# A change to a kernel

A Trainium2 kernel in raw Bass. Each change is traced through the code before it is run; then its result is given, and at the end why.

## The inputs

From the reference program:

~~~python
D_MODEL = 1024
BATCH = 1
SEQ = 512
DEPTH = 2
HEAD_DIM = 64
GROUP_HEADS = 4
GROUP_WIDTH = GROUP_HEADS * HEAD_DIM
N_GROUPS = 4
MIX_WIDTH = N_GROUPS * GROUP_WIDTH
BLOCK = 128
NEG_INF = -1e30
FOX_H = GROUP_HEADS
FOX_BIAS_INIT = 3.0
MLA_H = GROUP_HEADS
MLA_Q_RANK = D_MODEL // 4
MLA_KV_RANK = D_MODEL // 8
MLA_NOPE = HEAD_DIM
MLA_ROPE = HEAD_DIM // 2
MLA_V = HEAD_DIM
ROPE_THETA = 10000.0
SB_H = GROUP_HEADS
SWA_H = GROUP_HEADS
SWA_KV_H = 2
WINDOW = 128
D_FF = ((8 * D_MODEL + 767) // 768) * 256
ALPHA = (2.0 * DEPTH) ** 0.25
BETA = (8.0 * DEPTH) ** -0.25
SPLIT_SIZES = (
    FOX_H * HEAD_DIM, FOX_H * HEAD_DIM, FOX_H * HEAD_DIM, FOX_H,
    MLA_Q_RANK, MLA_KV_RANK, MLA_ROPE,
    SB_H * HEAD_DIM, SB_H * HEAD_DIM, SB_H * HEAD_DIM,
    SWA_H * HEAD_DIM, SWA_KV_H * HEAD_DIM, SWA_KV_H * HEAD_DIM,
)
IN_WIDTH = sum(SPLIT_SIZES)
MIX_WIDTH_2 = D_MODEL
DA_WIDTH = MIX_WIDTH_2 // 2
SC_WIDTH = MIX_WIDTH_2 // 4
DA_HEAD_DIM = 64
Q_BLOCK = 128
def setup_inputs(seed=0):
    out = dict(first_inputs(seed))
    for name, value in second_inputs(seed + 1).items():
        if name != "x":
            out[name + "_2"] = value
    return out
def setup_inputs(seed=0):
    import zlib
    import numpy as np
    out = dict(_drawn_inputs(seed))
    spreads = {}
    factors = {'fox_b_f': 26.392,
     'mla_g_q': 8.0,
     'mla_g_kv': 4.183,
     'swa_sinks': 3.68,
     'mix_g': 2.832,
     'ffn1_norm_2': 4.28,
     'lam_k1_2': 5.857,
     'lam_k2_2': 8.0,
     'subln_gain_2': 20.45,
     'lru_conv_b_2': 13.626,
     'lru_ba_2': 170.939,
     'lru_bx_2': 64.0,
     'ffn2_norm_2': 6.345,
     'final_norm_2': 21.102,
     'mix_norm_2': 3.077,
     'lru_wa_2': 3.109}
    for name, (base, spread) in spreads.items():
        noise = np.random.default_rng([zlib.crc32(name.encode()), seed]).standard_normal(out[name].shape)
        drawn = base * np.exp(spread * noise) if base else spread * noise
        out[name] = __import__('jax').numpy.asarray(drawn.astype(out[name].dtype))
    for name, factor in factors.items():
        out[name] = (out[name] * factor).astype(out[name].dtype)
    return out
~~~

## The kernel

This version passes the check below. Parts that the changes do not touch are left out, as marked.

~~~python
from contextlib import ExitStack, contextmanager
import math
import numpy as np
import concourse.bass as bass
from concourse import mybir
F32 = mybir.dt.float32
F32R = mybir.dt.float32r
ALU = mybir.AluOpType
ACT = mybir.ActivationFunctionType
AX = mybir.AxisListType
P = 128
D = 1024
S = 512
DEPTH = 2
HD = 64
DC = D // P
TT = S // P
# ... lines 18 to 23 left out
SLOTS = 4
# ... lines 25 to 54 left out
class Signal:
# ... lines 56 to 65 left out
        for key in mine:
# ... lines 67 to 70 left out
    def done(self, key, n=1):
        assert key not in self.events, (self.name, key)
        self.total += n
        self.events[key] = [self.total, {}]
        self.open[-1].append(key)
        self.counts.found[self.name] = self.events
        return self.sem, n
    def number(self, key, rounds=None):
# ... lines 79 to 83 left out
        for name, (each, total) in loops.items():
            value = value + each * (here[name] if name in here else total - 1 if rounds is None else rounds)
        return value
    def after(self, key, rounds=None):
        return self.sem, self.number(key, rounds)
    def before(self, key):
        return self.sem, self.number(key) - self.credit
    def carried(self, first, again):
# ... lines 92 to 94 left out
        (start, _), (later, loops) = known[self.name][first], known[self.name][again]
        name, _, i = self.counts.loops[-1]
        each = loops[name][0]
        assert later == start + each, (self.name, first, again)
# ... lines 99 to 105 left out
def build(nc, t, known):
    counts = Counts(known)
    loop = counts.loop
    with ExitStack() as ctx:
        def sb(name, shape, dt=F32):
            return ctx.enter_context(nc.sbuf_tensor(name, shape, dt))
        def overlay(*entries):
            with ExitStack() as scope:
                return [scope.enter_context(nc.sbuf_tensor(*entry)) for entry in entries]
        counts.signals = []
        def signal(name, credit=0):
            s = Signal(counts, ctx.enter_context(nc.semaphore(name)), name, credit)
            counts.signals.append(s)
            return s
        resid = sb("resid", [P, DC, S])
        raw = sb("raw", [P, SLOTS, UNIT])
        w_hi = sb("w_hi", [P, SLOTS, UNIT], F32R)
        w_lo = sb("w_lo", [P, SLOTS, UNIT], F32R)
        ident = sb("ident", [P, P])
        ident_r = sb("ident_r", [P, P], F32R)
        mask_r = sb("mask_r", [P, P], F32R)
        strict_r = sb("strict_r", [P, P], F32R)
        ones = sb("ones", [P, P])
        zero = sb("zero", [P, 1])
        par1 = sb("par1", [P, N1])
# ... lines 131 to 143 stand in the diff
        h_hi, h_lo = overlay(("h_hi", [P, FC, S], F32R), ("h_lo", [P, FC, S], F32R))
        (qmix, fox_k, fox_v, sb_k, sw_v, swa_k, cq, mla_q, mla_k, mla_v, rope, alibi,
         lat_hi, lat_lo) = overlay(
            ("qmix", [P, DC, S], F32), ("fox_k", [P, 2, S], F32), ("fox_v", [P, TT, 256], F32),
            ("sb_k", [P, 2, S], F32), ("sw_v", [P, TT, 384], F32), ("swa_k", [P, S], F32),
            ("cq", [P, 3, S], F32),
            ("mla_q", [P, 4, S], F32), ("mla_k", [P, 4, S], F32), ("mla_v", [P, TT, 256], F32),
            ("rope", [P, 4, S], F32), ("alibi", [P, 4, 256], F32R),
            ("lat_hi", [P, 3, S], F32R), ("lat_lo", [P, 3, S], F32R))
        (mix2, da_k, da_v, sc_c, sc_x, sc_b, lru_x, lru_g, xr, gate_r, gate_i, lru_a, lru_w, t5_hi, t5_lo) = overlay(
            ("mix2", [P, DC, S], F32), ("da_k", [P, 4, S], F32), ("da_v", [P, TT, S], F32),
# ... lines 155 to 159 left out
        _, mix_hi, mix_lo = overlay(("mix2_again", [P, DC, S], F32), ("mix_hi", [P, DC, S], F32R),
                                    ("mix_lo", [P, DC, S], F32R))
        bucket_of, rel, rel_far, rel_rows, rel_hi, rel_lo, bucket_r, t5_row = overlay(
# ... lines 163 to 165 left out
        sb("place_of_h", [P, 2 * FC * S])
# ... lines 167 to 171 left out
        def as_r(ap):
            return ap.bitcast(F32R)
        raw_in = [signal(f"raw_in{u}") for u in range(SLOTS)]
        const_in = signal("const_in")
# ... lines 176 to 181 stand in the diff
        hi_split = signal("hi_split")
        w_split = signal("w_split", SLOTS)
        w_used = signal("w_used", SLOTS)
        sums = signal("sums")
        scores_ready = signal("scores_ready")
        turned = signal("turned")
        a_read = signal("a_read", 2)
        s_read = signal("s_read", 4)
        x_hi = signal("x_hi")
        squared = signal("squared")
        rooted = signal("rooted")
        affine = signal("affine")
        gated = signal("gated")
        act_step = signal("act_step")
        v_read = signal("v_read", 2)
        x_lo = signal("x_lo")
        value = signal("value")
        centered = signal("centered")
        scaled = signal("scaled")
        diag_ready = signal("diag_ready")
        row_max = signal("row_max")
        probs_ready = signal("probs_ready")
        added = signal("added")
        product = signal("product")
        dve_step = signal("dve_step")
# ... lines 207 to 221 left out
        def _(pool):
            pool.sem_inc(w_split.sem, SLOTS)
# ... lines 224 to 236 left out
        def _(pe):
# ... lines 238 to 240 left out
            def v_bank(key):
                pe.wait_ge(*v_read.before(key))
                return bank_v[v_read.slot(key, 2)]
# ... lines 244 to 265 left out
            def project_rows(tag, n_units, cols):
                per = DC // n_units
                banks = [a_bank((tag, 0)), v_bank((tag, 1)), a_bank((tag, 2)), v_bank((tag, 3))]
                for n in range(n_units):
                    u = unit((tag, "unit", n))
                    for tile in range(TT):
# ... lines 272 to 276 left out
                        if n == n_units - 1 and tile < TT - 1:
                            mm.then_inc(*sums.done((tag, tile)))
                    mm.then_inc(*w_used.done((tag, "unit", n)))
            def token_sums(key, source, n=0, bank=stat_bank):
                for tile in range(TT):
# ... lines 282 to 284 left out
            def spread(tag, groups=1):
                for g in range(groups):
                    pe.wait_ge(*diag_ready.after((tag, g)))
                    pe.matmul(bank_s[g][:, :], ones[:, :], diag[:, g * TT:(g + 1) * TT, :], start=True, stop=True
# ... lines 289 to 299 left out
            def variance(tag):
                for c in range(0, DC, 2):
                    pe.wait_ge(*added.after((tag, "pair", c)))
                    token_sums((tag, "pair", c), squares[:, c, :], c // 2 * TT)
                spread(tag)
            def down(tag):
                for c in range(DC):
                    key = (tag, "down", c)
                    b = v_bank(key)
# ... lines 309 to 319 left out
            def ffn(tag, split, stats=None):
                for k in range(2):
# ... lines 322 to 324 left out
                    project((tag, "up0", k), v_bank)
                    if stats and k == 0:
                        spread(stats[0])
                with loop(pe, tag, FC // 2 - 1):
                    for k in range(2):
                        project((tag, "gate", k), a_bank)
                        project((tag, "up", k), v_bank)
                down(tag)
            def turn(key, source, n):
                pe.wait_ge(*probs_ready.after(key))
                b = a_bank(key)
# ... lines 336 to 342 stand in the diff
                    if lag <= n < len(items) + lag:
                        turn_item(n - lag)
                    if n > lag and items[n - lag - 1][1] == TT - 1:
                        finish(items[n - lag - 1][0])
                    if extra:
                        extra(n)
            heads = [(h, i) for h in range(4) for i in range(TT)]
            def values(tag, h, v, pt, rows, banded=False):
                pe.wait_ge(*a_read.after((tag, h, TT - 1)))
                b = v_bank((tag, "out", h))
                for j in range(TT):
# ... lines 354 to 357 left out
            def half(n):
                return slice(n * HD, (n + 1) * HD)
            def fox():
                def scores(item):
# ... lines 362 to 365 left out
                    pe.matmul(b[:, 0:n], qmix[r, c, cut], fox_k[r, c, 0:n], start=True, stop=True)
                    pe.matmul(b[:, 0:n], aug_q[:, h, cut], aug_k[:, 0:n], start=False, stop=True, skip_group_check=True)
                    pe.matmul(b[:, i * P:n], ident_r[:, :], mask_r[:, :], start=False, stop=True,
                              skip_group_check=True).then_inc(*scores_ready.done(key))
                pe.wait_ge(*act_step.after("aug"))
                pe.wait_ge(*dve_step.after("aug"))
                attend(heads, scores, lambda n: turn(("fox", *heads[n]), work[:, n % 4, :], heads[n][1] + 1),
                       lambda h: values("fox", h, lambda j, h: fox_v[:, j, half(h)], probs_t, half(h % 2)))
            def group_sums(tag, n):
                if n == 6:
                    early_sums(tag, added.after((tag, "squares")), cq[:, 0, :])
# ... lines 377 to 380 left out
            def mla():
                def scores(item):
                    h, i = item
                    key = ("mla", h, i)
# ... lines 385 to 389 left out
                attend(heads, scores, lambda n: turn(("mla", *heads[n]), work[:, n % 4, :], heads[n][1] + 1),
                       lambda h: values("mla", h, lambda j, h: mla_v[:, j, half(h)], probs_t, half(h % 2)),
                       lambda n: group_sums("fox", n))
            def swa():
                def scores(item):
# ... lines 395 to 400 left out
                    pe.matmul(b[:, 0:n - lo], qmix[r, 6 + h % 2, cut], swa_k[r, lo:n], start=True, stop=True)
                    pe.matmul(b[:, 0:n - lo], ident_r[:, :], alibi[:, h, 256 - (n - lo):256],
                              start=False, stop=True, skip_group_check=True).then_inc(*scores_ready.done(key))
                attend(heads, scores, lambda n: turn(("swa", *heads[n]), work[:, n % 4, :], min(heads[n][1], 1) + 1),
                       lambda h: values("swa", h, lambda j, h: sw_v[:, j, 256 + h // 2 * HD:256 + (h // 2 + 1) * HD], probs_t,
                                        half(h // 2), banded=True),
                       lambda n: group_sums("stick", n))
            def stick():
                def scores(item):
                    h, i = item
                    key = ("stick", h, i)
                    n, r = (i + 1) * P, half(h % 2)
                    b = s_bank(key)
# ... lines 414 to 422 stand in the diff
                    n, cut = (i + 1) * P, slice(i * P, (i + 1) * P)
                    lo = max(i - 1, 0) * P
                    for m in range(2):
                        key = ("diff", h, i, m)
# ... lines 427 to 433 left out
                attend(heads, scores,
                       lambda n: turn(("diff", *heads[n]), probs2[:, n % 4 * 2, :], heads[n][1] + 1),
                       lambda h: values("diff", h, lambda j, h: da_v[:, j, h * P:(h + 1) * P], probs2_t, slice(0, P)),
                       lambda n: head_sums(n))
            pe.sem_inc(w_used.sem, SLOTS)
# ... lines 439 to 441 left out
            for m in range(8):
                b = (v_bank if m % 2 else a_bank)(("t5", m))
# ... lines 444 to 447 left out
            with loop(pe, "layer1", DEPTH):
                project("kr", v_bank, lambda c: x_lo.carried(("in1", c), ("ln2", c)))
# ... lines 450 to 456 left out
                token_sums(("lat", "sum", 2), mla_q[:, 2, :], TT)
                for n in range(2):
                    project(("fk", n), v_bank)
# ... lines 460 to 463 left out
                for n in range(2):
                    project(("sk", n), v_bank)
                for n in range(2):
                    project(("wq", n), a_bank)
                banks = [a_bank(("sv", 0)), v_bank(("sv", 1)), a_bank(("sv", 2)), v_bank(("sv", 3))]
                first = w_used.slot(("sv", "unit", 0), SLOTS)
                assert first + 3 <= SLOTS
                rows_hi, rows_lo = (w[:, first:first + 3, :].rearrange("p s c -> p (s c)") for w in (w_hi, w_lo))
                for n, chunks in enumerate(((0, 1), (2, 3, 4), (5, 6, 7))):
                    pe.wait_ge(w_split.sem, w_used.number(("sv", "unit", 0)) + n)
                    for tile in range(TT):
# ... lines 475 to 479 left out
                        if n == 2 and tile < TT - 1:
                            mm.then_inc(*sums.done(("sv", tile)))
                    if n == 1:
                        mm.then_inc(*w_used.done(("sv", "unit", 0)))
                    if n == 2:
                        mm.then_inc(*w_used.done(("sv", "units"), 2))
# ... lines 486 to 524 left out
            with loop(pe, "layer2", DEPTH):
# ... lines 526 to 544 left out
                pe.wait_ge(*par_in.after("tables2"))
# ... lines 546 to 570 left out
        def _(act):
# ... lines 572 to 581 left out
            def copy_bank(key, ready, out, rows=slice(0, P), n=S, func=ACT.Copy, **kw):
                act.wait_ge(*ready.after(key))
                act.activation(out, a_bank(key)[rows, 0:n], func, **kw).then_inc(*a_read.done(key))
# ... lines 585 to 589 left out
            def early_squares(tag, n, source):
                if n == 4:
                    act.wait_ge(*v_read.after((tag, "out", 3)))
# ... lines 593 to 596 left out
            def keep_sums(key, g):
                act.wait_ge(*sums.after((key, "sum")))
                act.activation(small[:, g * TT:(g + 1) * TT], a_bank(key)[:, 0:TT], ACT.Copy).then_inc(*a_read.done(key))
# ... lines 600 to 622 left out
            def ffn(tag):
                def hidden(k, at, gate, up, h):
# ... lines 625 to 627 left out
                    act.wait_ge(*v_read.after((tag, up, k)))
# ... lines 629 to 655 left out
            def keep_turned(tag, n, pt, blocks):
                h, i = heads[n]
                key = (tag, h, i)
                if i == 0 and h >= 2:
                    act.wait_ge(*sums.after((tag, "out", h - 2)))
                act.wait_ge(*turned.after(key))
                lo = i + 1 - blocks
                act.activation(pt[:, h % 2, lo:i + 1, i * P:(i + 1) * P],
                               a_bank(key)[:, 0:blocks * P].rearrange("p (j q) -> p j q", q=P), ACT.Copy
                               ).then_inc(*a_read.done(key))
            heads = [(h, i) for h in range(4) for i in range(TT)]
            def softmax(tag, width, blocks, before=None, source=None):
                for n in range(len(heads) + 3):
                    if n < len(heads):
                        exp_item((tag, *heads[n]), work[:, n % 4, :], width(heads[n][1]), n)
                    if n >= 3:
                        keep_turned(tag, n - 3, probs_t, blocks(heads[n - 3][1]))
                    if before:
                        early_squares(before, n, source)
            act.sem_inc(a_read.sem, 2)
            act.sem_inc(s_read.sem, 4)
# ... lines 677 to 683 left out
            for m in range(0, 8, 2):
                copy_bank(("t5", m), sums, t5_row[:, m, :], n=T5W)
            act.wait_ge(*a_read.after(("t5", 6)))
            act.wait_ge(*v_read.after(("t5", 7)))
            act.dma_start(t5_dram.rearrange("m q w -> q m w"), t5_row[:, :, :]).then_inc(*t5_out.done("rows", 16))
            for c in range(DC):
                act.wait_ge(*x_in[c].after("x"))
                split_hi("in1", c, resid[:, c, :])
            act.wait_ge(*const_in.after("strict"))
# ... lines 693 to 698 stand in the diff
                act.dma_start(rope[:, :, :], t["rope"]).then_inc(*par_in.done("rope", 16))
                act.dma_start(mla_v[:, :, :], t["alibi"]).then_inc(*par_in.done("tables1", 16))
                for n in range(3):
                    copy_bank(("c", n), w_used, cq[:, n, :])
                    act.wait_ge(*a_read.after(("c", n)))
                    square(("lat", n), cq[:, n, :], mla_q[:, n, :])
                for n in range(2):
                    copy_bank(("fq", n), w_used, qmix[:, n, :], scale=HD ** -0.5)
                act.wait_ge(*par_in.after("tables1"))
                act.activation(alibi[:, :, :], mla_v[:, :, :], ACT.Copy).then_inc(*act_step.done("alibi_r"))
# ... lines 709 to 711 left out
                act.activation(f[:, 1, :], f[:, 0, :], ACT.Abs).then_inc(*act_step.done("f_abs"))
                act.wait_ge(*act_step.after("f_abs"))
                act.activation(f[:, 1, :], f[:, 1, :], ACT.Exp, scale=-1.0).then_inc(*act_step.done("f_exp"))
                act.wait_ge(*act_step.after("f_exp"))
                act.activation(f[:, 1, :], f[:, 1, :], ACT.Ln, bias=ones[0:4, 0:1]).then_inc(*act_step.done("f_ln"))
                rows_bank = lambda tag, tile, out, n: copy_bank((tag, tile), sums, out, n=n)
                for tile in (0, 2):
                    rows_bank("fv", tile, fox_v[:, tile, :], 256)
                for n in range(3):
                    act.wait_ge(*value.after(("lat", n)))
# ... lines 722 to 736 stand in the diff
                    k = len(tiles)
                    act.wait_ge(*(sums.after(("uv", n)) if n < 2 else w_used.after("ukv")))
                    act.activation(mla_v[:, tiles[0]:tiles[0] + k, :],
                                   a_bank(("uv", n))[:, 0:k * 256].rearrange("p (t c) -> p t c", t=k),
                                   ACT.Copy).then_inc(*a_read.done(("uv", n)))
                causal = lambda i: (i + 1) * P
                softmax("fox", causal, lambda i: i + 1)
# ... lines 744 to 760 stand in the diff
                act.wait_ge(*a_read.after("stick"))
                early_squares("swa", 4, qmix[:, 6:8, :])
                keep_sums("swa", 3)
                root("mixnorm", 4)
                apply_norm("mixnorm", 4, 2, xn_hi)
# ... lines 766 to 773 stand in the diff
                ffn_scaled("ffn1", "rms1")
                gained("rms2", C2["mix"], lambda c: act.wait_ge(*v_read.after(("ffn1", "down", c))))
                root("rms2", 1)
                act.dma_start(lru_w[:, :, :], t["lru_w"][l]).then_inc(*par_in.done("lru_w", 16))
                t5 = da_v[:, :, :].rearrange("p t c -> p (t c)").rearrange("p (m k) -> p m k", k=256)
                act.dma_start(t5, t["t5_skewed"]).then_inc(*par_in.done("tables2", 16))
                for n in range(2):
                    copy_bank(("lg", n), w_used, lru_g[:, n, :])
                for n in range(2):
                    copy_bank(("scc", n), w_used, sc_c[:, n, :])
                for n in range(2):
                    act.wait_ge(*value.after(("lg", n)))
                    act.activation(lru_g[:, n, :], lru_g[:, n, :], ACT.Gelu_apprx_tanh).then_inc(*act_step.done(("gelu", n)))
                for n in range(2):
                    copy_bank(("scb", n), w_used, sc_b[:, n, :])
                act.wait_ge(*par_in.after("tables2"))
                act.activation(t5_hi[:, :, :], t5, ACT.Copy).then_inc(*act_step.done("t5_hi"))
                lam = par2[:, C2["lam"]:C2["lam"] + 2]
                act.activation(small[:, 96:98], lam, ACT.Abs).then_inc(*act_step.done("lam_abs"))
                act.wait_ge(*act_step.after("lam_abs"))
                act.activation(small[:, 98:100], small[:, 96:98], ACT.Exp, scale=-1.0).then_inc(*act_step.done("lam_exp"))
                act.wait_ge(*sums.after("lam_sums"))
                act.activation(small[:, 66:68], stat_bank[:, 0:2], ACT.Exp).then_inc(*act_step.done("lam_sums"))
                for n in range(4):
                    copy_bank(("q2", n), w_used, mix2[:, n, :])
                for c in range(2):
                    for name, dest, column in (("r", gate_r, "ba"), ("i", gate_i, "bx")):
                        copy_bank(("gate", name, c), sums, dest[:, c, :], func=ACT.Sigmoid,
                                  bias=par2[:, C2[column] + c:C2[column] + c + 1])
                act.wait_ge(*a_read.after(("gate", "i", 1)))
                act.wait_ge(*dve_step.after("s8"))
                for c in range(2):
                    act.activation(lru_a[:, c, :], gate_r[:, c, :], ACT.Exp, scale=small[:, 104 + c:105 + c]
                                   ).then_inc(*act_step.done(("lru_a", c)))
                    act.activation(gate_r[:, c, :], gate_r[:, c, :], ACT.Tanh, scale=small[:, 102 + c:103 + c]
                                   ).then_inc(*act_step.done(("tanh", c)))
                for c in range(2):
                    act.wait_ge(*dve_step.after(("mult2", c)))
                    act.activation(gate_r[:, c, :], gate_r[:, c, :], ACT.Sqrt).then_inc(*act_step.done(("mult", c)))
                act.wait_ge(*dve_step.after("t5_lo"))
                for tile in (0, 2):
                    copy_bank(("v2", tile), sums, da_v[:, tile, :], scale=small[:, tile:tile + 1])
                for n in range(len(heads) + 3):
# ... lines 817 to 820 left out
                    if n >= 3:
                        keep_turned("diff", n - 3, probs2_t, heads[n - 3][1] + 1)
                    h = n // 4 - 2
                    if h in (0, 1) and n % 4 == 0:
                        act.wait_ge(*v_read.after(("diff", "out", h)))
# ... lines 826 to 828 left out
                for h in (2, 3):
                    act.wait_ge(*v_read.after(("diff", "out", h)))
                    square(("subln", h), mix2[:, h, :], work[:, h, :])
                root("subln", 4)
                apply_norm("subln", 4, 1, mix_hi)
                for c in range(4, DC):
                    act.wait_ge(*dve_step.after(("mix2", c)))
# ... lines 836 to 844 stand in the diff
        def _(dve):
            def v_bank(key):
                return bank_v[v_read.slot(key, 2)]
            def step(ins, key):
# ... lines 849 to 854 left out
            def diagonals(tag, groups, column):
                for g in range(groups):
                    for tile in range(TT):
                        j = g * TT + tile
                        ins = dve.tensor_scalar(diag[:, j, :], ident[:, :], small[:, column + j:column + j + 1],
                                                None, ALU.mult)
                    ins.then_inc(*diag_ready.done((tag, g)))
            def inverse_root(tag, groups, n, eps, source=stat_bank):
                dve.tensor_scalar(small[:, 0:groups * TT], source[:, 0:groups * TT], 1.0 / n, eps,
# ... lines 864 to 867 left out
            def inverse(tag, groups):
                dve.wait_ge(*rooted.after(tag))
                step(dve.reciprocal(small[:, 0:groups * TT], small[:, 16:16 + groups * TT]), (tag, "rstd"))
# ... lines 871 to 894 left out
            def factor(tag):
# ... lines 896 to 898 left out
                step(dve.tensor_copy(scale_by[:, :], bank_s[0][:, :]), (tag, "factor"))
            def gained_lo(tag, column, c):
                dve.wait_ge(*x_hi.after((tag, c)))
                dve.scalar_tensor_tensor(out=xn_lo[:, c, :], in0=resid[:, c, :], scalar=par2[:, column + c:column + c + 1],
# ... lines 903 to 905 left out
            def times_factor(out, signalled, ready, source=None):
                dve.wait_ge(*ready)
                dve.tensor_tensor(out, out if source is None else source, scale_by[:, :], ALU.mult).then_inc(*signalled)
# ... lines 909 to 933 left out
            def ffn(tag):
                def hidden(k, at, gate, up, h):
                    dve.wait_ge(*a_read.after((tag, gate, k)))
                    dve.wait_ge(*w_used.after((tag, up, k)))
                    dve.tensor_tensor(work[:, 2 + k, :], work[:, k, :], v_bank((tag, up, k))[:, :], ALU.mult
                                      ).then_inc(*v_read.done((tag, up, k)))
# ... lines 940 to 949 left out
            def ffn_scaled(tag, stats):
                factor(stats)
                def hidden(k, at, gate, up, h):
# ... lines 953 to 955 left out
                    dve.wait_ge(*v_read.after((tag, up, k)))
# ... lines 957 to 965 left out
            def down(tag, first, second, swap, after_chunk=None):
                for c in range(DC):
# ... lines 968 to 977 left out
                    ins.then_inc(*v_read.done(key))
                    if after_chunk:
                        after_chunk(c)
            def keep(key, ready, out, rows=slice(0, P), n=S):
                dve.wait_ge(*ready.after(key))
                dve.tensor_copy(out, v_bank(key)[rows, 0:n]).then_inc(*v_read.done(key))
# ... lines 984 to 1013 left out
            dve.sem_inc(v_read.sem, 2)
# ... lines 1015 to 1028 left out
            for m in range(1, 8, 2):
                keep(("t5", m), sums, t5_row[:, m, :], n=T5W)
# ... lines 1031 to 1033 left out
            dve.wait_ge(*act_step.after("strict_r"))
            with loop(dve, "layer1", DEPTH):
                dve.wait_ge(*par_in.after("tables1"))
                dve.wait_ge(*w_used.after("kr"))
                b = v_bank("kr")
# ... lines 1039 to 1042 left out
                dve.tensor_tensor(work[64:96, 3, :], b[32:64, :], rope[32:64, 3, :], ALU.mult
                                  ).then_inc(*v_read.done("kr"))
                dve.wait_ge(*v_read.after("kr"))
# ... lines 1046 to 1051 left out
                dve.tensor_scalar(small[:, 0:TT], stat_bank[:, 0:TT], 1.0 / 256, 1e-6, ALU.mult, ALU.add)
                dve.tensor_scalar(small[:, TT:2 * TT], stat_bank[:, TT:2 * TT], 1.0 / P, 1e-6, ALU.mult, ALU.add
                                  ).then_inc(*dve_step.done(("lat", "var")))
                inverse("lat", 2)
                for n in range(2):
                    keep(("fk", n), w_used, fox_k[:, n, :])
# ... lines 1058 to 1062 left out
                dve.wait_ge(*act_step.after("f_ln"))
# ... lines 1064 to 1066 left out
                step(dve.tensor_tensor_scan(work[0:4, 3, :], work[0:4, 0, :], work[0:4, 2, :], 0.0,
                                            ALU.mult, ALU.add), "cum0")
                dve.tensor_copy(cum[0:4, :], work[0:4, 3, :]).then_inc(*dve_step.done("cum"))
                for tile in (1, 3):
                    dve.wait_ge(*(sums.after(("fv", 1)) if tile == 1 else w_used.after(("fv", "unit", 1))))
# ... lines 1072 to 1085 stand in the diff
                step(dve.tensor_tensor(work[0:4, 3, :], cum[0:4, :], work[0:4, 2, :], ALU.subtract), "cum_lo")
                one_hot = ident[0:4, 0:4].unsqueeze(2).to_broadcast([4, 4, S])
                for r, part in ((0, 2), (64, 3)):
                    dve.tensor_scalar(aug_k[r:r + 4, :], cum[0:4, :], 0.0, 1.0, ALU.mult, ALU.add)
# ... lines 1090 to 1095 stand in the diff
                    b = v_bank(key)
                    dve.tensor_scalar(mla_q[0:HD, h, :], b[0:HD, :], 96.0 ** -0.5, None, ALU.mult
                                      ).then_inc(*dve_step.done(("q_plain", h)))
                    dve.tensor_tensor(mla_q[64:96, h, :], b[64:96, :], rope[64:96, 0, :], ALU.mult
                                      ).then_inc(*v_read.done(key))
                dve.wait_ge(*w_used.after("uq"))
                b = v_bank(("uq", 4))
# ... lines 1103 to 1105 left out
                ins.then_inc(*v_read.done(("uq", 4)))
                dve.wait_ge(*v_read.after(("uq", 4)))
                for h in range(4):
                    dve.tensor_tensor(mla_q[64:96, h, :], mla_q[64:96, h, :], work[64:96, h, :], ALU.add
                                      ).then_inc(*dve_step.done(("mla_q", h)))
# ... lines 1111 to 1129 stand in the diff
                softmax("swa", lambda i: min(i + 1, 2) * P + 1, lambda h: (half(h // 2), qmix[half(h // 2), 6 + h % 2, :]),
                        "stick")
                early_add("swa")
                dve.wait_ge(*a_read.after("swa"))
                inverse_root("mixnorm", 4, 256, 1e-6, small)
                apply_norm("mixnorm", 4, 2, lambda c: qmix[:, c, :], lambda c: col(par1, C1, "mix_g", c), xn_hi, xn_lo)
                for c in range(DC):
                    dve.wait_ge(*w_used.after(("wo", c)))
                    dve.scalar_tensor_tensor(out=resid[:, c, :], in0=resid[:, c, :], scalar=ALPHA,
                                             in1=v_bank(("wo", c))[:, :], op0=ALU.mult, op1=ALU.add
                                             ).then_inc(*v_read.done(("wo", c)))
                    sum_chunks("ln1", c, v_read.after(("wo", c)))
                norm_ln("ln1", True)
# ... lines 1143 to 1149 stand in the diff
                ffn_scaled("ffn1", "rms1")
                down("ffn1", 1.0, 0.5, True, lambda c: gained_lo("rms2", C2["mix"], c))
                for m, (q, k) in enumerate((("lq1", "lk1"), ("lq2", "lk2"))):
                    ins = dve.tensor_tensor(small[0:HD, 64 + m:65 + m], par2[0:HD, C2[q]:C2[q] + 1],
                                            par2[0:HD, C2[k]:C2[k] + 1], ALU.mult)
# ... lines 1155 to 1158 left out
                for n in range(2):
                    times_factor(lru_x[:, n, :], v_read.done(("lx", n)), w_used.after(("lx", n)), v_bank(("lx", n))[:, :])
                dve.wait_ge(*v_read.after(("lx", 1)))
                for c in range(2):
                    w = lambda k: par2[:, C2["lru_w"] + 2 * k + c:C2["lru_w"] + 2 * k + c + 1]
                    step(dve.tensor_scalar(xr[:, c, :], lru_x[:, c, :], w(3), col(par2, C2, "lru_b", c),
# ... lines 1165 to 1169 left out
                for n in range(2):
                    key = ("scx", n)
                    times_factor(sc_c[:, n, :], dve_step.done(("scc", n)), a_read.after(("scc", n)))
                    times_factor(sc_x[:, n, :], v_read.done(key), w_used.after(key), v_bank(key)[:, :])
                    dve.wait_ge(*dve_step.after(("scc", n)))
                    dve.wait_ge(*v_read.after(key))
                    step(dve.tensor_tensor(sc_x[:, n, :], sc_c[:, n, :], sc_x[:, n, :], ALU.mult), ("sc", n))
                for c in range(2):
                    w = lambda k: par2[:, C2["sc_w"] + 2 * k + c:C2["sc_w"] + 2 * k + c + 1]
# ... lines 1179 to 1186 left out
                dve.wait_ge(*act_step.after("t5_hi"))
                t5 = da_v[:, :, :].rearrange("p t c -> p (t c)").rearrange("p (m k) -> p m k", k=256)
                dve.tensor_tensor(t5_lo[:, :, :], t5, t5_hi[:, :, :].bitcast(F32), ALU.subtract).then_inc(*dve_step.done("t5_lo"))
                dve.wait_ge(*act_step.after("lam_exp"))
# ... lines 1191 to 1199 left out
                step(dve.tensor_scalar(s, par2[:, C2["lam"]:C2["lam"] + 2], -1.0, 0.0, ALU.mult, ALU.max), "sp6")
# ... lines 1201 to 1203 left out
                dve.wait_ge(*act_step.after("lam_sums"))
                step(dve.tensor_tensor(small[:, 68:69], small[:, 67:68], small[:, 66:67], ALU.subtract), "lam0")
                dve.tensor_scalar(small[:, 126:127], small[:, 68:69], par2[:, N2:N2 + 1], None, ALU.subtract
# ... lines 1207 to 1209 left out
                for n in range(4):
                    dve.wait_ge(*a_read.after(("q2", n)))
                    dve.scalar_tensor_tensor(out=mix2[:, n, :], in0=mix2[:, n, :], scalar=HD ** -0.5, in1=scale_by[:, :],
                                             op0=ALU.mult, op1=ALU.mult).then_inc(*dve_step.done(("q2", n)))
                for n in range(4):
                    times_factor(da_k[:, n, :], v_read.done(("k2", n)), w_used.after(("k2", n)), v_bank(("k2", n))[:, :])
                for c in range(2):
                    dve.wait_ge(*act_step.after(("tanh", c)))
# ... lines 1218 to 1221 left out
                for c in range(2):
                    step(dve.tensor_tensor(xr[:, c, :], xr[:, c, :], gate_i[:, c, :], ALU.mult), ("ix", c))
                    dve.wait_ge(*act_step.after(("mult", c)))
# ... lines 1225 to 1227 left out
                    dve.wait_ge(*act_step.after(("gelu", c)))
                    dve.tensor_tensor(mix2[:, 6 + c, :], lru_x[:, c, :], lru_g[:, c, :], ALU.mult
                                      ).then_inc(*dve_step.done(("mix2", 6 + c)))
                for tile in (1, 3):
                    dve.wait_ge(*(sums.after(("v2", 1)) if tile == 1 else w_used.after(("v2", "unit", 3))))
                    dve.tensor_scalar(da_v[:, tile, :], v_bank(("v2", tile))[:, :], small[:, tile:tile + 1], None, ALU.mult
                                      ).then_inc(*v_read.done(("v2", tile)))
                for n in range(len(heads) + 5):
# ... lines 1236 to 1254 left out
                    if n >= 5 and heads[n - 5][1] == TT - 1:
                        h = heads[n - 5][0]
                        keep(("diff", "out", h), sums, mix2[:, h, :])
                dve.wait_ge(*a_read.after(("subln", 1)))
                dve.wait_ge(*sums.after((("subln", 3), "sum")))
                step(dve.tensor_copy(small[:, 2 * TT:4 * TT], stat_bank[:, 2 * TT:4 * TT]), ("subln", "sums"))
# ... lines 1261 to 1263 left out
                    split_lo("subln", c, mix2[:, c, :], mix_hi, mix_lo)
                for c in range(DC):
                    dve.wait_ge(*w_used.after(("wout", c)))
                    dve.tensor_tensor(resid[:, c, :], resid[:, c, :], v_bank(("wout", c))[:, :], ALU.add
# ... lines 1268 to 1274 stand in the diff
                dve.scalar_tensor_tensor(out=resid[:, c, :], in0=resid[:, c, :], scalar=col(par2, C2, "final", c),
                                         in1=scale_by[:, :], op0=ALU.mult, op1=ALU.mult).then_inc(*scaled.done(("final", c)))
    return counts.found
def _cols_unit(w):
    return w.reshape(DC, P, P).transpose(1, 0, 2).reshape(P, UNIT)
# ... lines 1280 to 1293 left out
def _units(a):
# ... lines 1295 to 1297 left out
    for l in range(DEPTH):
        w = a["w_in"][l]
        cut = dict(zip("fq fk fv fg cq ckv kr sq sk sv wq wk wv".split(), np.split(
            w, np.cumsum([256, 256, 256, 4, 256, 128, 32, 256, 256, 256, 256, 128]), axis=1)))
        first = np.zeros((D, P), np.float32)
        first[:, 0:4] = cut["fg"]
        first[:, 32:64] = cut["kr"][:, half_of]
        first[:, 64:96] = cut["kr"]
        wq = cut["wq"].reshape(D, 4, HD)[:, pairs].reshape(D, 256)
        out.append(_cols_unit(first))
# ... lines 1308 to 1311 left out
        out += _proj_units(cut["sq"]) + _proj_units(cut["sk"]) + _proj_units(wq)
        rows = np.concatenate([cut["sv"], cut["wv"]], 1).reshape(DC, P, 384).transpose(1, 0, 2)
        out += list(rows.reshape(P, 3, UNIT).transpose(1, 0, 2)) + _proj_units(cut["wk"])
# ... lines 1315 to 1318 left out
        ukv[:, 0:512] = a["mla_w_ukv"][l].reshape(P, 4, 2, HD).transpose(0, 2, 1, 3).reshape(P, 512)
        out.append(ukv)
        wo = a["w_o"][l].copy()
        wo[768:] = wo[768:].reshape(4, HD, D)[pairs].reshape(256, D)
# ... lines 1323 to 1333 left out
def _parameters(a):
    pairs = [0, 2, 1, 3]
    par1 = np.zeros((DEPTH, P, N1), np.float32)
    par2 = np.zeros((DEPTH + 1, P, N2 + 2), np.float32)
# ... lines 1338 to 1368 left out
    par2[DEPTH] = par2[DEPTH - 1]
    return par1, par2, lru_w
def _tables():
# ... lines 1372 to 1379 left out
    scale = f32(96.0 ** -0.5)
# ... lines 1381 to 1393 left out
def arrays(inputs):
    a = {k: np.asarray(v) for k, v in inputs.items()}
    par1, par2, lru_w = _parameters(a)
# ... lines 1397 to 1399 left out
def program(nc, ins):
    t = {name: nc.dram_tensor(f"in_{name}", a.shape, F32, kind="ExternalInput").ap() for name, a in ins.items()}
    t["out"] = nc.dram_tensor("out_0", (P, DC, S), F32, kind="ExternalOutput").ap()
    rows = nc.dram_tensor("t5_rows", (8, P, T5W), F32, kind="Internal")
# ... lines 1404 to 1419 left out
~~~

## The check

Each version is built for the chip and then run in the instruction-level simulator with its race detector on. The run must end, and the outputs must be finite and agree with the reference within bounds. A version can fail by a data race, a semaphore race, a deadlock, NaN or inf, wrong values, a read of memory that it has not written, or a refusal by the build. The simulator fills memory that was never written with NaN and refuses most reads of bytes that still belong to an earlier tile.

## Change 1, to the kernel above

~~~diff
--- before.py
+++ after.py
@@ -131,13 +131,12 @@
         par2 = sb("par2", [P, N2 + 2])
         small = sb("small", [P, 128])
         cum = sb("cum", [4, S])
-        scale_by = sb("scale_by", [P, S])
-        diag = sb("diag", [P, 4 * TT, P])
+        scale_by, diag = overlay(("scale_by", [P, S], F32), ("diag", [P, 4 * TT, P], F32))
+        aug_k, aug_q = overlay(("aug_k", [P, S], F32R), ("aug_q", [P, 4, S], F32R))
+        sb("place_of_factors", [P, 5 * S])
         work = sb("work", [P, 4, S])
         xn_hi, xn_lo = overlay(("xn_hi", [P, DC, S], F32R), ("xn_lo", [P, DC, S], F32R))
-        probs_t, probs, aug_q, aug_k = overlay(
-            ("probs_t", [P, 2, TT, S], F32), ("probs", [P, 3, S], F32),
-            ("aug_q", [P, 4, S], F32R), ("aug_k", [P, S], F32R))
+        probs_t, probs = overlay(("probs_t", [P, 2, TT, S], F32), ("probs", [P, 4, S], F32))
         probs2_t, probs2 = overlay(("probs2_t", [P, 2, TT, S], F32), ("probs2", [P, 8, S], F32))
         squares, = overlay(("squares", [P, DC, S], F32))
         sb("place_of_xn", [P, 2 * DC * S])
@@ -176,6 +175,7 @@
         rel_in = signal("rel_in")
         x_in = [signal(f"x_in{c}") for c in range(DC)]
         par_in = signal("par_in")
+        par2_in = signal("par2_in")
         t5_out = signal("t5_out")
         out_done = signal("out_done")
         fills = signal("fills")
@@ -336,7 +336,8 @@
                 for j in range(n):
                     mm = pe.transpose(b[:, j * P:(j + 1) * P], source[:, j * P:(j + 1) * P], ident[:, :])
                 mm.then_inc(*turned.done(key))
-            def attend(items, scores, turn_item, finish, extra=None, lag=3):
+            def attend(items, scores, turn_item, finish, extra=None):
+                lag = 3
                 for n in range(len(items) + lag + 1):
                     if n < len(items):
                         scores(items[n])
@@ -414,9 +415,9 @@
                     pe.matmul(b[:, 0:n], qmix[r, 4 + h // 2, i * P:n], sb_k[r, h // 2, 0:n], start=True, stop=True)
                     pe.matmul(b[:, i * P:n], ident_r[:, :], strict_r[:, :], start=False, stop=True,
                               skip_group_check=True).then_inc(*scores_ready.done(key))
-                attend(heads, scores, lambda n: turn(("stick", *heads[n]), probs[:, n % 3, :], heads[n][1] + 1),
+                attend(heads, scores, lambda n: turn(("stick", *heads[n]), probs[:, n % 4, :], heads[n][1] + 1),
                        lambda h: values("stick", h, lambda j, h: sw_v[:, j, half(h)], probs_t, half(h % 2)),
-                       lambda n: group_sums("mla", n), 2)
+                       lambda n: group_sums("mla", n))
             def diff():
                 def scores(item):
                     h, i = item
@@ -693,6 +694,7 @@
             act.activation(ident_r[:, :], ident[:, :], ACT.Copy).then_inc(*act_step.done("ident_r"))
             act.activation(mask_r[:, :], work[:, 0, 0:P], ACT.Copy).then_inc(*act_step.done("mask_r"))
             act.activation(strict_r[:, :], work[:, 0, P:2 * P], ACT.Copy).then_inc(*act_step.done("strict_r"))
+            act.dma_start(par2[:, :], t["par2"][0]).then_inc(*par2_in.done("first", 16))
             with loop(act, "layer1", DEPTH) as l:
                 act.wait_ge(*t5_out.after("rows"))
                 act.dma_start(par1[:, :], t["par1"][l]).then_inc(*par_in.done("par1", 16))
@@ -722,15 +724,15 @@
                     split_hi("lat", n, cq[:, n, :], lat_hi)
                 for n in range(2):
                     copy_bank(("sq", n), w_used, qmix[:, 4 + n, :], scale=HD ** -0.5)
-                for n in range(2):
-                    copy_bank(("wq", n), w_used, qmix[:, 6 + n, :], scale=HD ** -0.5)
-                for tile in (0, 2):
-                    rows_bank("sv", tile, sw_v[:, tile, :], 384)
                 act.wait_ge(*dve_step.after("cum_lo"))
                 for h in range(4):
                     for r, part in ((0, 2), (64, 3)):
                         ins = act.activation(aug_q[r:r + 4, h, :], work[0:4, part, :], ACT.Copy, scale=ident[0:4, h:h + 1])
                 ins.then_inc(*act_step.done("aug"))
+                for n in range(2):
+                    copy_bank(("wq", n), w_used, qmix[:, 6 + n, :], scale=HD ** -0.5)
+                for tile in (0, 2):
+                    rows_bank("sv", tile, sw_v[:, tile, :], 384)
                 for h in range(4):
                     copy_bank(("uk", h), sums, mla_k[0:HD, h, :], rows=slice(0, HD))
                 for n, tiles in enumerate(UV_TILES):
@@ -744,17 +746,17 @@
                 act.wait_ge(*sums.after(("fox", "out", 3)))
                 softmax("mla", causal, lambda i: i + 1, "fox", qmix[:, 0:2, :])
                 act.wait_ge(*sums.after(("mla", "out", 3)))
-                for n in range(len(heads) + 2):
+                for n in range(len(heads) + 3):
                     if n < len(heads):
                         key, w = ("stick", *heads[n]), (heads[n][1] + 1) * P
                         b = bank_s[s_read.slot(key, 4)]
                         act.wait_ge(*scores_ready.after(key))
-                        act.activation(probs[:, n % 3, 0:w], b[:, 0:w], ACT.Sigmoid).then_inc(*act_step.done((*key, "beta")))
+                        act.activation(probs[:, n % 4, 0:w], b[:, 0:w], ACT.Sigmoid).then_inc(*act_step.done((*key, "beta")))
                         if n >= 2:
                             act.wait_ge(*dve_step.after(("stick", *heads[n - 2], "products")))
                         act.activation(work[:, n % 2, 0:w], b[:, 0:w], ACT.Sigmoid, scale=-1.0).then_inc(*s_read.done(key))
-                    if n >= 2:
-                        keep_turned("stick", n - 2, probs_t, heads[n - 2][1] + 1)
+                    if n >= 3:
+                        keep_turned("stick", n - 3, probs_t, heads[n - 3][1] + 1)
                     early_squares("mla", n, qmix[:, 2:4, :])
                 act.wait_ge(*sums.after(("stick", "out", 3)))
                 softmax("swa", lambda i: min(i + 1, 2) * P + 1, lambda i: min(i, 1) + 1, "stick", qmix[:, 4:6, :])
@@ -766,8 +768,7 @@
                 norm_ln("ln1", ("ln1_g", "ln1_b"), True)
                 ffn("ffn")
                 norm_ln("ln2", ("ln2_g", "ln2_b"), True)
-            act.dma_start(par2[:, :], t["par2"][0]).then_inc(*par_in.done("par2", 16))
-            act.wait_ge(*par_in.after("par2"))
+            act.wait_ge(*par2_in.after("first"))
             act.wait_ge(*x_lo.after(("ln2", DC - 1)))
             gained("first", C2["ffn1"], lambda c: None)
             with loop(act, "layer2", DEPTH) as l:
@@ -836,9 +837,9 @@
                     split_hi("subln", c, mix2[:, c, :], mix_hi)
                 gained("rms3", C2["ffn2"], lambda c: act.wait_ge(*v_read.after(("wout", c))))
                 act.wait_ge(*x_lo.after(("rms3", DC - 1)))
-                act.dma_start(par2[:, :], t["par2"][l + 1]).then_inc(*par_in.done("par2_next", 16))
+                act.dma_start(par2[:, :], t["par2"][l + 1]).then_inc(*par2_in.done("next", 16))
                 ffn_scaled("ffn2", "rms3")
-                act.wait_ge(*par_in.after("par2_next"))
+                act.wait_ge(*par2_in.after("next"))
                 gained("next", C2["ffn1"], lambda c: act.wait_ge(*v_read.after(("ffn2", "down", c))))
             root("final", 1)
         @block.vector
@@ -1072,14 +1073,7 @@
                     dve.tensor_copy(fox_v[:, tile, :], v_bank(("fv", tile))[:, 0:256]).then_inc(*v_read.done(("fv", tile)))
                 for n in range(3):
                     split_lo("lat", n, cq[:, n, :], lat_hi, lat_lo)
-                for n in range(2):
-                    keep(("sk", n), w_used, sb_k[:, n, :])
-                for tile in (1, 3):
-                    dve.wait_ge(*(sums.after(("sv", 1)) if tile == 1 else w_used.after(("sv", "units"))))
-                    dve.tensor_copy(sw_v[:, tile, :], v_bank(("sv", tile))[:, 0:384]).then_inc(*v_read.done(("sv", tile)))
-                keep("wk", w_used, swa_k[:, :])
-                dve.wait_ge(*v_read.after("wk"))
-                dve.sem_inc(*v_read.done("skipped"))
+                dve.wait_ge(*dve_step.after("cum"))
                 dve.tensor_copy(as_r(work[0:4, 2, :]), cum[0:4, :]).then_inc(*dve_step.done("cum_hi"))
                 step(dve.tensor_copy(aug_q[:, :, :], zero[:, 0:1].unsqueeze(2).to_broadcast([P, 4, S])), "aug_zero")
                 step(dve.tensor_copy(aug_k[:, :], zero[:, 0:1].to_broadcast([P, S])), "aug_k0")
@@ -1090,6 +1084,14 @@
                     dve.tensor_scalar(aug_k[r + 32:r + 36, :], work[0:4, part, :], -1.0, None, ALU.mult)
                     ins = dve.tensor_copy(aug_q[r + 32:r + 36, :, :], one_hot)
                 ins.then_inc(*dve_step.done("aug"))
+                for n in range(2):
+                    keep(("sk", n), w_used, sb_k[:, n, :])
+                for tile in (1, 3):
+                    dve.wait_ge(*(sums.after(("sv", 1)) if tile == 1 else w_used.after(("sv", "units"))))
+                    dve.tensor_copy(sw_v[:, tile, :], v_bank(("sv", tile))[:, 0:384]).then_inc(*v_read.done(("sv", tile)))
+                keep("wk", w_used, swa_k[:, :])
+                dve.wait_ge(*v_read.after("wk"))
+                dve.sem_inc(*v_read.done("skipped"))
                 for h in range(4):
                     key = ("uq", h)
                     dve.wait_ge(*sums.after(key))
@@ -1111,19 +1113,19 @@
                 causal = lambda i: (i + 1) * P
                 softmax("fox", causal, lambda h: (half(h % 2), qmix[half(h % 2), h // 2, :]))
                 softmax("mla", causal, lambda h: (half(h % 2), qmix[half(h % 2), 2 + h // 2, :]), "fox")
-                for n in range(1, len(heads) + 4):
+                for n in range(1, len(heads) + 5):
                     if n <= len(heads):
                         h, i = heads[n - 1]
                         key, w, k = ("stick", h, i), (i + 1) * P, (n - 1) % 2
-                        tail, beta = work[:, 2 + k, :], probs[:, (n - 1) % 3, :]
+                        tail, beta = work[:, 2 + k, :], probs[:, (n - 1) % 4, :]
                         dve.wait_ge(*s_read.after(key))
                         step(dve.tensor_tensor_scan(tail[:, 0:w][:, ::-1], work[:, k, 0:w][:, ::-1],
                                                     zero[:, 0:1].to_broadcast([P, w]), 1.0, ALU.mult, ALU.add),
                              (*key, "products"))
                         dve.tensor_tensor(beta[:, 0:w - 1], beta[:, 0:w - 1], tail[:, 1:w], ALU.mult
                                           ).then_inc(*probs_ready.done(key))
-                    if n >= 4 and heads[n - 4][1] == TT - 1:
-                        h = heads[n - 4][0]
+                    if n >= 5 and heads[n - 5][1] == TT - 1:
+                        h = heads[n - 5][0]
                         keep(("stick", "out", h), sums, qmix[half(h % 2), 4 + h // 2, :], half(h % 2))
                     if n == 5:
                         early_add("mla")
@@ -1143,7 +1145,7 @@
                 ffn("ffn")
                 down("ffn", ALPHA, 1.0, False, lambda c: sum_chunks("ln2", c, v_read.after(("ffn", "down", c))))
                 norm_ln("ln2", True)
-            dve.wait_ge(*par_in.after("par2"))
+            dve.wait_ge(*par2_in.after("first"))
             for c in range(DC):
                 gained_lo("first", C2["ffn1"], c)
             with loop(dve, "layer2", DEPTH):
@@ -1268,7 +1270,7 @@
                                       ).then_inc(*v_read.done(("wout", c)))
                     gained_lo("rms3", C2["ffn2"], c)
                 ffn_scaled("ffn2", "rms3")
-                dve.wait_ge(*par_in.after("par2_next"))
+                dve.wait_ge(*par2_in.after("next"))
                 down("ffn2", 1.0, 0.5, True, lambda c: gained_lo("next", C2["ffn1"], c))
             factor("final")
             for c in range(DC):
~~~

### Trace

1. Hunks in the diff's order.
 - `scale_by`/`diag` become an overlay sharing bytes with `aug_k`/`aug_q`, covered by `place_of_factors`. `probs` goes from 3 to 4 slots, and the aug tensors leave the xn region.
 - New semaphore `par2_in`.
 - `attend` loses its `lag` argument and uses 3. Stick transposes from `probs[:, n % 4, :]`.
 - The first `par2` load moves ahead of the layer 1 loop.
 - ACT: the `aug_q` writes move ahead of the `wq` and `sv` copies.
 - ACT stick: 4 slots, and `keep_turned` lags by 3.
 - ACT and DVE waits on `par2` use `par2_in`.
 - DVE: the cum/aug block moves ahead of `sk`, `sv`, `wk`, with a new wait on `cum`.
 - DVE stick: 4 slots, output kept at lag 5.

2. Sizes. `scale_by` is 512·4 = 2048 B and `diag` 16·128·4 = 8192 B. `aug_k` is 2048 B and `aug_q` 4·512·4 = 8192 B. `place_of_factors` is 5·512·4 = 10240 B, which equals both pairs. So `aug_k` lies on `scale_by` and `aug_q` on `diag`, with no growth over the former separate tensors. In the xn place (8192 elements), `probs_t` takes 0 to 4096 and `probs` 4096 to 6144. Both fit.

3. Does zeroing `aug_q` overwrite a `diag` that PE still reads? The last earlier use in the layer is the `lat` norm. Its spread reads `diag` groups 0 and 1, and the result scales `cq`. Before the aug block DVE runs `split_lo("lat", n, cq[:, n, :], lat_hi, lat_lo)` for n = 0, 1, 2. That needs ACT's `split_hi("lat", ...)`, issued after `act.wait_ge(*value.after(("lat", n)))`. The body producing `value` is left out, but it is the normalised `cq`, which cannot exist before the spread's matmul. Both groups are therefore consumed before `aug_zero`.

4. Does anything write `diag` or `scale_by` while aug is live? Between the aug writes and fox, DVE does `sk`, `sv`, `wk`, `uq` and the mla_q adds; none of the printed lines touches those two. During fox, mla, stick and swa only `small` and token sums appear. The next `diagonals` belong to `mixnorm`, after DVE has kept the attention outputs, whose matmuls follow fox's scores in PE order. `scale_by` is printed as read in layer 2 only. The second layer 1 trip reaches aug after DVE has consumed the `ln2` results.

5. The moved aug block once came after `dve.wait_ge(*v_read.after("wk"))`. That wait covered xn reads by the projections, since aug stood on xn; those bytes are no longer involved. It also covered completion of `cum`, read by `cum_hi`. The new `dve.wait_ge(*dve_step.after("cum"))` replaces this, which matters because the Trainium skill's Vector page says the drain does not make a same-engine read-after-write safe. The wait on `wk` itself travels with `skipped`, so that increment remains ordered.

6. Work rows. `cum_hi` writes `work[0:4, 2, :]`, read earlier by the `cum0` scan, a signalled step. `cum_lo` writes `work[0:4, 3, :]`, read by the `cum` copy, now waited on. ACT reads parts 2 and 3 after `cum_lo`. Later printed DVE work writes use partitions 64 to 95. ACT next writes `work[:, n % 4, :]` after fox scores, which follow PE's waits on both "aug" keys. ACT writes aug_q rows 0–3 and 64–67; DVE's `one_hot` rows are 32–35 and 96–99, so these are disjoint.

7. Can the reorder deadlock? ACT waits for `cum_lo` before reading `wq`. DVE reaches `cum_lo` needing `f_ln`, the `fv` banks and lat `x_hi`, all produced ahead of `wq` on ACT or ahead of `sk` on PE. PE may stall on the `sk` or `wq` banks meanwhile, but `cum_lo` does not depend on them. The `v_read` order remains `fv`, `sk`, `sv`, `wk`, `skipped`, `uq`, and the `a_read` order `sq`, `wq`, `sv`, `uk`, so bank slots are unchanged. No cycle.

8. Stick, first trips. PE n = 3 does scores(3), turn(0); ACT n = 3 does item 3, then keep_turned(0); DVE n = 4 multiplies item 3. At n = 4, ACT overwrites slot 0, last holding item 0. Is PE's read of it finished? ACT's keep_turned(0) at n = 3 waited on `turned` for item 0, which fires on the last transpose. DVE's writes to that slot preceded that through `probs_ready`. With three slots this lag would have collided at n = 3; four close it.

9. Middle trip. PE n = 7: scores(7), turn(4), finish(0), since `items[3][1] == 3`. `values` waits for `a_read` of item 3, which ACT gives at n = 6. That needed turned(3) at PE n = 6, probs_ready(3) at DVE n = 4, and s_read(3) at ACT n = 3. DVE keeps output 0 at n = 8, after item 7, whose score PE issued before finish(0). ACT's write of `work[:, n % 2]` still waits for the products of item n−2.

10. Last trips. PE's range is 20: turn(15) at n = 18, finish(3) at n = 19. ACT's range is 19: keep_turned(15) at n = 18. DVE runs 1 to 20: output 3 at n = 20. All 16 items and four outputs are covered. For item 8 the `probs_t` half waits on output 0.

11. Does the sum bank keep its order among turned banks? PE runs `early_sums` at n = 6 after turn(3). ACT's matching lines 593 to 596 are left out, but `early_squares` follows keep_turned(n−3), as in the mla and swa loops that already use lag 3. DVE's `early_add("mla")` at n = 5 needs ACT n = 4's squares, which wait on mla output 3, kept beforehand. PE n = 6 follows both.

12. `par2`. The early DMA writes a separate tensor that no printed layer 1 line reads. ACT and DVE wait for 16 of `par2_in`; each "next" adds 16, giving 32 then 48, and is issued only after ACT waited for the preceding load. One DMA is in flight per value, so no other load can fill the count. On `par_in`, `lru_w` and `tables2` may fly together, yet the wait is for `tables2`, the full total of both.

13. Remaining `attend` callers pass no lag: stick's fifth argument is gone, and diff, mla and swa pass at most `extra`. All `par_in` uses of "par2" and "par2_next" in printed code are replaced.

14. No fault follows from the printed lines. The riskiest new access is DVE's zeroing of `aug_q` over `diag`; the lat `split_lo` chain orders it after PE's spread. The forecast is a pass, with leftover doubt in the unprinted helper bodies.

Verdict before the run: it passes the check (chance of passing: 88 in 100).

### Result

The version passed the check.

## Why change 1 passed

A near version failed with a data race:

~~~text
RaceCondition: Single-core race (core 0)
READ(cum) without proper synchronization with prior op WRITE(cum) which is DVE instruction #46, but this READ is only synchronized with DVE instructions through #45.
Prior Instruction I-8772 : DVE TensorCopy wait:S[dve_step]>=R[DVE_tmp_8769] out=[dt.float32@cum_set:[[512, 4], [1, 512]]] in=[dt.float32@work_set+1536:[[2048, 4], [1, 512]]]  update:S[dve_step]++1
Current Instruction I-8795 : DVE TensorCopy out=[dt.float32r@work_set+1024:[[2048, 4], [1, 512]]] in=[dt.float32@cum_set:[[512, 4], [1, 512]]]  update:S[dve_step]++1
~~~

From that version to this one (the hunks that bear on the fault; 6 others are left out):

~~~diff
--- before.py
+++ after.py
@@ -1073,4 +1074,5 @@
                 for n in range(3):
                     split_lo("lat", n, cq[:, n, :], lat_hi, lat_lo)
+                dve.wait_ge(*dve_step.after("cum"))
                 dve.tensor_copy(as_r(work[0:4, 2, :]), cum[0:4, :]).then_inc(*dve_step.done("cum_hi"))
                 step(dve.tensor_copy(aug_q[:, :, :], zero[:, 0:1].unsqueeze(2).to_broadcast([P, 4, S])), "aug_zero")
~~~

The place most easily broken is the aug block that DVE now runs ahead of `sk`, `sv` and `wk`. Its first line reads `cum[0:4, :]`, written by `dve.tensor_copy(cum[0:4, :], work[0:4, 3, :]).then_inc(*dve_step.done("cum"))` on the same engine. In the kernel before the change, `dve.wait_ge(*v_read.after("wk"))` stood in front of the block and waited for a later DVE instruction, so `cum` was covered. The move leaves that wait behind, and `dve.wait_ge(*dve_step.after("cum"))` takes its place.

The near version has the move without this line. Its message names the pair: I-8772, the write of `cum` (DVE #46), and I-8795, the `float32r` copy into `work`, printed with no wait and synchronized only through #45.

The rule comes from the message: DVE program order is not enough, and a completion wait or an explicit drain must cover the write. The Trainium skill's Vector page agrees that the drain does not make a same-engine read-after-write safe, but it also measures that one intervening DVE op removes the stale read. The `fv` copies and `split_lo` calls stand between here, so harm on a chip is doubtful (not run).

The stick ring holds because four `probs` slots match the lag of 3.

The trace in hindsight. The forecast was right. Step 5 decided it: it named the wait lost by the move and the added line that replaces it, which is exactly the near version's fault. Steps 8 to 10 recount correctly: slot 0 is rewritten at n = 4, after `keep_turned` of item 0 at n = 3.

Step 4 is false in a detail: "`scale_by` is printed as read in layer 2 only". The final loop, after layer 2, also reads it with `in1=scale_by[:, :]`. No harm follows, since no aug write comes later. Step 13 miscounts: the `2` that stick no longer passes was the sixth argument of `attend`, `lag`, and the fifth, `extra`, stays as `lambda n: group_sums("mla", n)`. Step 6 is too wide where it says that later printed DVE writes of `work` use partitions 64 to 95: stick's scan writes `work[:, 2 + k, :]` on every partition, harmlessly, since fox's scores waited on both "aug" keys long before.

Steps 3, 4, 6 and 11 rested partly on left-out bodies (`value`, the diagonals calls, `step`, `early_sums`). The pass settles in the simulator the doubts over the `diag` overlay and the sum bank order; the chip is not run.

To carry over. When a block of Vector instructions moves ahead of a wait, list every earlier read and write on that same engine that the wait also covered, and check that a completion wait or an explicit drain for each still precedes the block's access that conflicts with it.
